# Two-layer trunk: Mamba mixer, stick-breaking attention, mixture-of-experts feed-forward, layer norms

A Trainium2 kernel in raw Bass, and a series of changes to it. Each change is traced through the code, then its result is given.

The kernel runs a Mamba mixer, then stick-breaking attention, each followed by a mixture-of-experts stage with residuals and layer norms, with one instruction stream per engine. The SP queue streams weights into a six-unit `ring`, and the first down-projection weights of each expert round into `aside`; the PE multiplies into PSUM, while ACT and DVE evacuate PSUM and do the pointwise work. One SBUF tensor, `phase`, holds 15616 fp32 columns per partition and is carved several times, so expert buffers and attention buffers share bytes. Only counted semaphores order the engines: each consumer waits for a count that its producer raises, and a weight fill into bytes already used waits until their last reader is done.

## The inputs

The reference program's inputs, by name, type and shape:

~~~text
x: float32 [1, 256, 1024]
meta_tokens: float32 [16, 1024]
mamba_w_in: float32 [1, 1024, 5152]
mamba_conv_w: float32 [1, 4, 3072]
mamba_conv_b: float32 [1, 3072]
mamba_dt_bias: float32 [1, 32]
mamba_a_log: float32 [1, 32]
mamba_d_skip: float32 [1, 32]
mamba_norm_w: float32 [1, 2048]
mamba_w_out: float32 [1, 2048, 1024]
sb_w_q: float32 [1, 1024, 1024]
sb_w_o: float32 [1, 1024, 1024]
shared_w_k: float32 [1024, 1024]
shared_w_v: float32 [1024, 1024]
ln_mix_g: float32 [2, 1024]
ln_mix_b: float32 [2, 1024]
ln_ffn_g: float32 [2, 1024]
ln_ffn_b: float32 [2, 1024]
router_w: float32 [1024, 16]
router_b: float32 [16]
moe_w_gate: float32 [2, 16, 1024, 512]
moe_w_up: float32 [2, 16, 1024, 512]
moe_w_down: float32 [2, 16, 512, 1024]
~~~

## The kernel

This version passes the check below. Parts that the changes do not touch are left out, as marked.

~~~python
from contextlib import ExitStack
import concourse.bass as bass
from concourse import mybir
F32 = mybir.dt.float32
I32 = mybir.dt.int32
ALU = mybir.AluOpType
ACT = mybir.ActivationFunctionType
AX = mybir.AxisListType
P = 128
D_MODEL = 1024
KD = D_MODEL // P
META = 16
SEQ = 256
L = META + SEQ
TILES = [(0, META), (META, P), (META + P, P)]
DEPTH = 2
ALPHA = (2.0 * DEPTH) ** 0.25
EPS = 1e-5
TOP = 40.0
HEADS = 32
HD = 64
GROUPS = 4
HPG = HEADS // GROUPS
D_INNER = HEADS * HD
KI = D_INNER // P
CONV_TILES = KI + 2 * GROUPS
CONV_W = 4
SB_HEADS = 16
N_EXP = 16
N_GRP = 4
PER_GRP = N_EXP // N_GRP
D_EXP = 512
HALF = D_EXP // 2
CAP = 64
NEVER = 1e6
PAIRS = N_EXP // 2
PICKS = PAIRS + 1
UNIT = 4096
RING = 6
WARM = dict(route=6, ranks=6, norm=6)
class Link:
    def __init__(self, eng, sem):
        self.eng, self.sem, self.n = eng, sem, 0
    def __call__(self, ins):
        self.n += 1
        ins.then_inc(self.sem, 1)
        self.eng.wait_ge(self.sem, self.n)
def build_trunk(nc, x, meta_tokens, mamba_w_in, mamba_conv_w, mamba_conv_b, mamba_dt_bias,
                mamba_a_log, mamba_d_skip, mamba_norm_w, mamba_w_out, sb_w_q, sb_w_o,
                shared_w_k, shared_w_v, ln_mix_g, ln_mix_b, ln_ffn_g, ln_ffn_b,
                router_w, router_b, moe_w_gate, moe_w_up, moe_w_down, out, stop="", step=CAP):
    cap = CAP
    MAX_ROUNDS = -(-L // step)
    ctx = ExitStack()
    with ctx:
        def sb(name, shape, dt=F32):
            return ctx.enter_context(nc.sbuf_tensor(name, shape, dt))
        def sem(name):
            return ctx.enter_context(nc.semaphore(name))
        ps = ctx.enter_context(nc.psum_tensor("ps", [P, 8, 512], F32))
# ... lines 61 to 81 left out
        alog = sb("alog", [HEADS, 1])
        rbias = sb("rbias", [N_EXP, 1])
        epsc = sb("epsc", [P, 1])
        wdt = sb("wdt", [P, KD, HEADS])
        rw = sb("rw", [P, KD, N_EXP])
        logit = sb("logit", [N_EXP, L])
        route = sb("route", [P, 12, 3 * N_EXP])
        cmpb = sb("cmpb", [P, 3, 3 * N_EXP * PER_GRP])
        lower = sb("lower", [P, PER_GRP, PER_GRP])
        higher = sb("higher", [P, PER_GRP, PER_GRP])
        rank = sb("rank", [P, 3, N_EXP + 2])
        gate = sb("gate", [P, 3, N_EXP + 2])
        rmax = sb("rmax", [P, 4])
        extra = sb("extra", [1, 1], I32)
        PHASE = 15616
        phase = sb("phase", [P, PHASE])
        def carver():
            at = [0]
            def take(*shape, rows=P):
                n = 1
                for s in shape:
                    n *= s
                assert at[0] + n <= PHASE, at[0] + n
                v = phase[0:rows, at[0]:at[0] + n]
                at[0] += n
                if len(shape) == 2:
                    v = v.rearrange("p (a b) -> p a b", a=shape[0])
                if len(shape) == 3:
                    v = v.rearrange("p (a b c) -> p a b c", a=shape[0], b=shape[1])
                return v
            return take
# ... lines 113 to 127 left out
        def squares(grp):
            return xsT[:, 4 * grp:4 * grp + 4, :]
        def rms(grp, inv):
            return bcT[:, GROUPS * inv + grp, :]
# ... lines 132 to 135 left out
        dte = sb("dte", [P, 3, HEADS])
        acum = sb("acum", [P, 3, HEADS])
        take = carver()
        sq = take(KD, L)
        xg = take(KD, 2 * cap)
        sg = take(2, HALF)
        hid = take(2, HALF)
        hidT = take(4, 2 * cap)
        ysb = take(D_MODEL)
        pick = take(3, 2 * cap)
        give = take(3, 2 * cap)
        giveT = take(L)
        stat = take(2, L)
        aside = take(2, UNIT)
        take = carver()
        kT = take(KD, L)
        qT = take(KD, SEQ)
        oT = take(KD, SEQ)
        soft = take(2, 1024)
        wts = take(2, 1024)
        kz = take(KD, 64)
        vz = take(KD, P, rows=64)
        vtok = tok
        s_const = sem("s_const")
        s_xin = sem("s_xin")
        s_par = sem("s_par")
        s_par2 = sem("s_par2")
        s_wsm = sem("s_wsm")
        s_cstep = sem("s_cstep")
        s_dve = sem("s_dve")
        s_act = sem("s_act")
        s_ready0 = sem("s_ready0")
        s_skip = sem("s_skip")
        s_rw = sem("s_rw")
        class Ring:
            def __init__(self, name):
                self.full = [sem(f"{name}_full{s}") for s in range(RING)]
        def cols(w, lo, hi):
            return w[:, lo:hi].rearrange("(k p) f -> p k f", p=P)
# ... lines 175 to 180 left out
        R_M, R_A = Ring("rm"), Ring("ra")
        BASE_M = 0
        BASE_A = 2
        def unit(base, n):
            return ring[:, (base + n) % RING, :]
        def fills(base, n):
            return 16 * (n // RING + 1)
        class Path:
            def __init__(self, tag):
                self.full = [sem(f"{tag}_full{s}") for s in range(3)]
                self.aside_full = sem(f"{tag}_aside_full")
                self.pick_ready = sem(f"{tag}_pick_ready")
                self.gathered = sem(f"{tag}_gathered")
                self.xg_ready = sem(f"{tag}_xg_ready")
                self.give_ready = sem(f"{tag}_give_ready")
                self.give_turned = sem(f"{tag}_give_turned")
                self.giveT_ready = sem(f"{tag}_giveT_ready")
                self.up_done = sem(f"{tag}_up_done")
                self.silu_done = sem(f"{tag}_silu_done")
                self.hid_ready = sem(f"{tag}_hid_ready")
                self.hid_turned = sem(f"{tag}_hid_turned")
                self.hidT_ready = sem(f"{tag}_hidT_ready")
                self.down_done = sem(f"{tag}_down_done")
                self.y_ready = sem(f"{tag}_y_ready")
                self.spread = sem(f"{tag}_spread")
                self.added = sem(f"{tag}_added")
        first_path, further_path = Path("first"), Path("further")
        FILL = 64
        SLOT_BASE = [1, 2]
        def slot_unit(layer, slot, e):
            return 2 * ((SLOT_BASE[layer] + slot) % 3) + e
        s_ranked = sem("s_ranked")
# ... lines 213 to 221 left out
        s_htok = sem("s_htok")
        htok_before = [0, 6]
        s_lnx = sem("s_lnx")
        s_lnm = sem("s_lnm")
        s_lnc = sem("s_lnc")
        s_lnq = sem("s_lnq")
        s_lnv = sem("s_lnv")
        s_lns = sem("s_lns")
        s_lnn = sem("s_lnn")
        s_ln = sem("s_ln")
        names = ("tin", "tin_e", "ptr", "ptr_e", "acr", "proj", "conv_done", "xbc", "z_read", "dtx", "dtn", "dte_e",
                 "dtea", "da_t", "daT_r", "da_r", "acp", "acs", "dte_x", "bt", "btok", "xtr", "xdt", "bc",
                 "cb", "cbm", "dd", "expd", "expc", "mt", "cs", "yps", "yadd", "xde", "stps", "stup",
                 "zsilu", "yz", "rsq", "rps", "rsd", "yn", "outp", "outr")
        m = {n: sem(f"m_{n}") for n in names}
        anames = ("kq", "kq_e", "v", "v0", "v_e", "blocks", "vz", "z", "bound", "e", "ln", "sp", "arg", "w", "o", "o_e",
                  "outp", "outr", "fin", "fin_e", "store")
        a = {n: sem(f"a_{n}") for n in anames}
        rnd_tokens = [TILES, TILES[1:]]
        C0 = [0, META]
        def tiles_of(layer):
            return [(t, o, n) for t, (o, n) in enumerate(TILES) if t >= layer]
        block = ctx.enter_context(nc.Block())
        @block.gpsimd
        def _(pool):
            g = nc.gpsimd
            for n, (t, v) in enumerate(((ident, 1.0), (upto, 1.0), (after, 1.0), (before, 1.0),
                                        (negfrom, -1.0), (lower, 1.0), (higher, 1.0), (never, -1e30))):
                g.memset(t[:], v).then_inc(s_cstep, 1)
            g.memset(negfrom0[:], 0.0).then_inc(s_cstep, 1)
            g.memset(epsc[:], EPS).then_inc(s_cstep, 1)
# ... lines 253 to 257 left out
            def select(t, op, cm, pattern):
                g.affine_select(out=t, in_=t, compare_op=op, fill=0.0, base=0, pattern=pattern,
                                channel_multiplier=cm).then_inc(s_const, 1)
# ... lines 261 to 294 left out
        def _(sp):
            def send(sem_, base, n, src):
                dst = unit(base, n)
                if len(src.shape) == 3:
                    dst = dst.rearrange("p (a b) -> p a b", a=src.shape[1])
                sp.dma_start(dst, src).then_inc(sem_, 16)
# ... lines 301 to 304 left out
            for n, src in enumerate(mamba_units):
# ... lines 306 to 320 left out
                if n >= RING:
                    sp.wait_ge(m["proj"], 1 + 4 * (n - RING + 1))
                if n >= 10:
                    dst = unit(BASE_M, n).rearrange("p (a b) -> p a b", a=KI)
                    sp.dma_start(dst, src).then_inc(R_M.full[(BASE_M + n) % RING], 16)
                else:
                    send(R_M.full[(BASE_M + n) % RING], BASE_M, n, src)
            def send_half(p, layer, slot, i, half, before=(None, None)):
                for e in range(2):
                    if before[e]:
                        sp.wait_ge(*before[e])
                    dst = ring[:, slot_unit(layer, slot, e), :].rearrange("p (k g f) -> p k g f", k=KD, g=2)
                    for g_, w in enumerate((moe_w_gate[layer], moe_w_up[layer])):
                        src = w[bass.ds(2 * i + e, 1), :, half * HALF:(half + 1) * HALF]\
                            .rearrange("o (k p) f -> p (o k) f", p=P)
                        sp.dma_start(dst[:, :, g_, :], src).then_inc(p.full[slot], 16)
            def send_down(p, layer, slot, i):
                for e in range(2):
                    at, sem_ = (aside[:, e, :], p.aside_full) if slot is None else \
                               (ring[:, slot_unit(layer, slot, e), :], p.full[slot])
                    dst = at.rearrange("p (b d) -> p b d", b=4)
                    for b2 in range(2):
                        src = moe_w_down[layer][bass.ds(2 * i + e, 1), b2 * HALF:(b2 + 1) * HALF, :]\
                            .rearrange("o (b p) d -> p (o b) d", p=P)
                        sp.dma_start(dst[:, 2 * b2:2 * b2 + 2, :], src).then_inc(sem_, 16)
            def moe_round(p, layer, q0, before):
                send_half(p, layer, 0, 0, 0, before[0:2])
                send_half(p, layer, 1, 0, 1, before[2:4])
                if before[6]:
                    sp.wait_ge(*before[6])
                send_down(p, layer, None, 0)
                send_half(p, layer, 2, 1, 0, before[4:6])
                sp.wait_ge(p.up_done, 2 * q0 + 1)
                send_down(p, layer, 0, 1)
                sp.wait_ge(p.up_done, 2 * q0 + 2)
                send_half(p, layer, 1, 1, 1)
                sp.wait_ge(p.up_done, 2 * q0 + 3)
                send_half(p, layer, 2, 2, 0)
                sp.wait_ge(p.up_done, 2 * q0 + 4)
                send_half(p, layer, 1, 2, 1)
                with sp.Fori(3, PAIRS) as i:
                    q = q0 + i
                    sp.wait_ge(p.up_done, 2 * q - 1)
                    send_half(p, layer, 2, i, 0)
                    sp.wait_ge(p.down_done, q - 1)
                    send_down(p, layer, 0, i - 1)
                    sp.wait_ge(p.up_done, 2 * q)
                    send_half(p, layer, 1, i, 1)
                sp.wait_ge(p.up_done, 2 * (q0 + PAIRS) - 1)
                send_down(p, layer, 2, PAIRS - 1)
            def moe_stream(layer, before, rounds_before):
                moe_round(first_path, layer, layer * PAIRS, before)
                sp.wait_ge(s_routed, layer + 1)
                further = sp.value_load(extra[0:1, 0:1], min_val=0, max_val=MAX_ROUNDS - 1)
                with sp.If(further > 0):
                    with sp.Fori(0, further) as rr:
                        done = sp.snap(rounds_before + rr)
                        sp.wait_ge(s_ranked, done + 1)
                        moe_round(further_path, layer, done * PAIRS, (None,) * 7)
                    sp.wait_ge(s_lnm, 2 * layer + 2)
                return further
            if stop == "mamba":
                return
            op = m["outp"]
            further = moe_stream(0, ((m["proj"], 37), (m["proj"], 41), (op, 2), (op, 4), (op, 6), (op, 8), (m["yn"], KI)), 0)
            if stop == "moe0":
                return
            pf = first_path
            free = [(pf.down_done, PAIRS - 1)] * 2 + [(pf.up_done, 2 * PAIRS)] * 2 + \
                   [(pf.down_done, PAIRS)] * 2 + [(a["kq"], 4), (a["kq"], 8)]
            for n, src in enumerate(attn_units):
                sp.wait_ge(*free[n])
                send(R_A.full[(BASE_A + n) % RING], BASE_A, n, src)
            if stop == "attn":
                return
            moe_stream(1, ((a["kq"], 12), (a["kq"], 16), (a["v0"], 1), (a["v0"], 2), (a["outp"], 4), (a["outp"], 8),
                           (a["o_e"], KD)),
                       further)
        @block.tensor
        def _(pe):
# ... lines 401 to 417 left out
            for k in range(KD):
                last = mm(ps[0:HEADS, 0, 0:L], wdt[:, k, :], hT[:, k, :], start=(k == 0), stop=(k == KD - 1))
            last.then_inc(m["proj"], 1)
            def project(n_unit, j, bank):
                w = unit(BASE_M, n_unit).rearrange("p (k f) -> p k f", k=KD)
                if j == 0:
                    pe.wait_ge(R_M.full[(BASE_M + n_unit) % RING], fills(BASE_M, n_unit))
                for k in range(KD):
                    last = mm(ps[:, bank, 0:L], w[:, k, j * P:(j + 1) * P], hT[:, k, :],
                              start=(k == 0), stop=(k == KD - 1))
                last.then_inc(m["proj"], 1)
                return last
            def stay_warm(n):
                for _ in range(n):
                    mm(ps[:, 7, 0:256], ident[:, :],
                       ident[:, :].unsqueeze(1).broadcast_to([P, 2, P]), start=True, stop=True)
            def add_mean(i, k):
                c0 = C0[i // 2]
                if i % 2 == 0:
                    pe.wait_ge(s_lnx, KD * (i // 2) + k + 1)
                ins = mm(ps[:, 0, c0:L], mean_model[:, :], rT[:, k, c0:L], start=(k == 0), stop=(k >= KD - 2),
                         skip_group_check=True)
                if k == KD - 1:
                    ins.then_inc(s_lnm, 1)
            def layer_norm(i):
                c0 = C0[i // 2]
                add_mean(i, KD - 1)
                for k in range(KD):
                    if k % 2 == 0:
                        pe.wait_ge(s_lnq, 4 * i + k // 2 + 1)
                    last = mm(ps[:, 1, c0:L], mean_model[:, :], sq[:, k, c0:L], start=(k == 0), stop=(k == KD - 1))
                last.then_inc(s_lnv, 1)
                stay_warm(WARM["norm"])
# ... lines 451 to 627 left out
            def moe_round(p, l, done):
# ... lines 629 to 638 left out
                def up(slot, fill, half):
                    pe.wait_ge(p.full[slot], FILL * fill)
                    for kk in range(KD):
                        for e in range(2):
                            w = ring[:, slot_unit(l, slot, e), :].rearrange("p (k f) -> p k f", k=KD)
                            last = mm(ps[e * 64:e * 64 + cap, half, :], xg[:, kk, e * cap:(e + 1) * cap],
                                      w[:, kk, :], start=(kk == 0), stop=(kk == KD - 1))
                    last.then_inc(p.up_done, 1)
                def turn_hidden(q, half):
                    pe.wait_ge(p.hid_ready, 2 * q + half + 1)
                    for j in range(2):
                        last = tr(ps[:, 2, j * P:(j + 1) * P], hid[:, half, j * P:(j + 1) * P], ident[:, :])
                    last.then_inc(p.hid_turned, 1)
                def turn_gates(q):
                    pe.wait_ge(p.give_ready, q + 1)
                    for t, o, n in reversed(tl):
                        last = tr(ps[:, 3, o:o + n], give[0:n, t, :], ident[0:n, 0:n])
                    last.then_inc(p.give_turned, 1)
                def down(q, slot, fill):
                    pe.wait_ge(p.hidT_ready, 2 * q + 2)
                    pe.wait_ge(p.aside_full if slot is None else p.full[slot], FILL * fill)
                    for b in range(4):
                        for dh in range(2):
# ... lines 662 to 666 left out
                    last.then_inc(p.down_done, 1)
                def spread(q, last_=False):
                    pe.wait_ge(p.giveT_ready, q + 1)
                    pe.wait_ge(p.y_ready, q + 1)
# ... lines 671 to 687 left out
                def finish_up(q, first):
                    if not first:
                        pe.wait_ge(p.added, 4 * q)
                    turn_hidden(q, 1)
                    turn_gates(q)
                def pair(i, q, first, second=False, last_=False):
                    pe.wait_ge(p.xg_ready, q + 1)
                    if first:
# ... lines 696 to 730 left out
                        moe_round(further_path, l, pe.snap(rounds_before + rr))
                return further
            if stop == "mamba":
                return
            further = moe(0, 0)
            layer_norm(1)
            if stop == "moe0":
                return
            for j in range(2 * KD):
                w = unit(BASE_A, j // 4).rearrange("p (k f) -> p k f", k=KD)
                if j % 4 == 0:
                    pe.wait_ge(R_A.full[(BASE_A + j // 4) % RING], fills(0, j // 4))
                if j >= 4:
                    pe.wait_ge(a["kq_e"], j - 3)
                c0 = 0 if j < KD else META
                for k in range(KD):
                    if j == 0:
                        pe.wait_ge(s_ln, KD + k + 1)
                    last = mm(ps[:, j % 4, c0:L], w[:, k, (j % 4) * P:(j % 4 + 1) * P], hT[:, k, c0:L],
                              start=(k == 0), stop=(k == KD - 1))
                last.then_inc(a["kq"], 1)
            def scores(j):
                b = 3 * (j % 2)
                if j >= 2:
                    pe.wait_ge(a["w"], j - 1)
                for h in range(2):
                    r_ = slice(64 * h, 64 * h + 64)
                    mm(ps[:, b + h, 0:256], kT[r_, j, META:META + P], qT[r_, j, :],
                       start=True, stop=False, skip_group_check=True)
                for h in range(2):
                    r_ = slice(64 * h, 64 * h + 64)
                    mm(ps[:, b + h, 256:384], kT[r_, j, META + P:L], qT[r_, j, P:SEQ],
                       start=False, stop=False, skip_group_check=True)
                mm(ps[0:64, b + 2, 0:256], kz[:, j, :], qT[:, j, :],
                   start=True, stop=False, skip_group_check=True).then_inc(a["z"], 1)
            for half in range(2):
                w = unit(BASE_A, 4 + half).rearrange("p (k f) -> p k f", k=KD)
                pe.wait_ge(R_A.full[(BASE_A + 4 + half) % RING], fills(0, 4 + half))
                for t, (o, n) in enumerate(TILES[1:]):
                    for k in range(KD):
                        last = mm(ps[:, 4 + 2 * half + t, :], hT[:, k, o:o + n], w[:, k, :],
                                  start=(k == 0), stop=(k == KD - 1))
                    last.then_inc(a["v"], 1)
                pe.wait_ge(a["kq_e"], 2 * KD)
                if half == 1:
                    pe.wait_ge(a["vz"], 2)
                for k in range(KD):
                    wk = w[:, k, :].rearrange("p (j h d) -> p j h d", j=4, h=2)
                    for h in range(2):
                        last = mm(ps[32 * h:32 * h + META, 3, 0:256], hT[:, k, 0:META], wk[:, :, h, :],
                                  start=(k == 0), stop=(k == KD - 1))
                last.then_inc(a["v0"], 1)
                if half == 0:
                    scores(0)
            pe.wait_ge(a["v_e"], 4)
            pe.wait_ge(a["vz"], 4)
            def log_weights(j):
                b, s_ = 3 * (j % 2), soft[:, j % 2, :]
# ... lines 789 to 791 left out
                for h in range(2):
# ... lines 793 to 799 left out
                    last = mm(ps[32 * h:32 * h + META, b + 2, 128:256], negones[:, 0:META], s2,
                              start=False, stop=True, skip_group_check=True)
                last.then_inc(a["arg"], 1)
            def values(j):
                w_ = wts[:, j % 2, :]
                o_ = ps[:, 6 + j % 2, :]
                pe.wait_ge(a["w"], j + 1)
                if j >= 2:
                    pe.wait_ge(a["o_e"], j - 1)
                mm(o_[:, 0:256], vz[:, j, :], w_[0:64, 768:1024], start=True, stop=False, skip_group_check=True)
                for h in range(2):
# ... lines 811 to 823 left out
            values(KD - 1)
            pe.wait_ge(a["o_e"], KD)
            for mt in range(KD):
                w = unit(BASE_A, 6 + mt // 4).rearrange("p (k f) -> p k f", k=KD)
                if mt % 4 == 0:
                    pe.wait_ge(R_A.full[(BASE_A + 6 + mt // 4) % RING], fills(0, 6 + mt // 4))
                if mt >= 4:
                    pe.wait_ge(s_lnx, KD + mt - 3)
# ... lines 832 to 843 left out
            for half in range(2):
                for t in (1, 2):
                    o, n = TILES[t]
                    for k in range(4):
                        pe.wait_ge(s_ln, 3 * KD + 4 * half + k + 1)
                        last = tr(ps[:, 2 + n_, k * P:(k + 1) * P], hT[:, 4 * half + k, o:o + n], ident[:, :])
                    last.then_inc(a["fin"], 1)
                    n_ += 1
        @block.scalar
        def _(act):
            sc = nc.scalar
            A = sc.activation
# ... lines 856 to 860 left out
            for g6 in range(6):
# ... lines 862 to 864 left out
                A(hT[:, 4 * half:4 * half + 4, o:o + n],
                  ps[:, g6 % 4, :].rearrange("p (k n) -> p k n", k=4)[:, :, 0:n], ACT.Copy).then_inc(m["tin_e"], 1)
            act.wait_ge(s_ready0, 32)
            A(dtv[9][:, 0:1], alog[:, :], ACT.Exp).then_inc(m["dtea"], 1)
            act.wait_ge(m["dtn"], 1)
            A(dtv[2], dtv[1], ACT.Exp).then_inc(m["dtea"], 1)
            for c in range(CONV_TILES):
                if c == 13:
                    act.wait_ge(m["acp"], 1)
                    A(acT[:, :], ps[0:HEADS, 7, 0:L], ACT.Copy).then_inc(m["acs"], 1)
                    for t, (o, n) in enumerate(TILES):
                        A(dte[0:n, t, :], ps[0:n, 6, t * 32:t * 32 + 32], ACT.Exp).then_inc(m["dte_x"], 1)
                if c == 16:
                    for t in range(2):
                        n = TILES[t][1]
                        act.wait_ge(m["bt"], t + 1)
                        A(btok[0:n, t, :], ps[0:n, 4 + t, :], ACT.Copy).then_inc(m["btok"], 1)
                act.wait_ge(m["conv_done"], c + 1)
                dst = bcT[:, c, :] if c < 8 else xsT[:, c - 8, :]
                A(dst, convw[:, c % 3, :], ACT.Silu).then_inc(m["xbc"], 1)
            zt = 0
            def z_tile():
                nonlocal zt
                if zt < KI:
                    act.wait_ge(m["proj"], 1 + CONV_TILES + zt + 1)
                    if zt == 0:
                        act.wait_ge(m["da_r"], 3)
                    A(zT[:, zt, :], ps[:, 6 + zt % 2, 0:L], ACT.Copy).then_inc(m["z_read"], 1)
                    zt += 1
            z_tile()
            for q in range(3 * GROUPS):
# ... lines 896 to 908 left out
                if q < 3:
                    z_tile()
            act.wait_ge(m["z_read"], KI)
            for grp in range(GROUPS):
                zg = zT[:, 4 * grp:4 * grp + 4, :]
# ... lines 914 to 921 left out
            def layer_norm(i):
                c0 = C0[i // 2]
                col = 16 + (i % 2) * 32 + (i // 2) * 8
                sc.preload_act_table(ACT.Sqrt)
                for quarter in range(4):
                    act.wait_ge(s_lnc, 4 * i + quarter + 1)
                    ks = slice(2 * quarter, 2 * quarter + 2)
                    A(sq[:, ks, c0:L], rT[:, ks, c0:L], ACT.Square).then_inc(s_lnq, 1)
                act.wait_ge(s_lnv, i + 1)
                A(stat[:, 0, c0:L], ps[:, 1, c0:L], ACT.Sqrt, bias=epsc[:, 0:1]).then_inc(s_lns, 1)
                for k in range(KD):
                    act.wait_ge(s_lnn, KD * i + k + 1)
                    A(hT[:, k, c0:L], rT[:, k, c0:L], ACT.Identity, scale=par2[:, col + k:col + k + 1],
                      bias=par2[:, col + 16 + k:col + 17 + k]).then_inc(s_ln, 1)
            layer_norm(0)
            def router(l):
                c0 = C0[l]
                act.wait_ge(s_router, l + 1)
                if l == 0:
                    act.wait_ge(s_rw, 32)
                A(logit[:, c0:L], ps[0:N_EXP, 2, c0:L], ACT.Identity, bias=rbias[:, 0:1]).then_inc(s_logit, 1)
                sc.preload_act_table(ACT.Exp)
                act.wait_ge(s_below, l + 1)
# ... lines 945 to 952 left out
            def moe_round(p, l, done):
                c0 = C0[l]
                def take_xg(q):
                    act.wait_ge(p.gathered, q + 1)
                    A(xg[:, 0:4, :], ps[:, 6, :].rearrange("p (k c) -> p k c", k=4)[:, :, 0:2 * cap], ACT.Copy)
                    A(xg[:, 4:8, :], ps[:, 7, :].rearrange("p (k c) -> p k c", k=4)[:, :, 0:2 * cap], ACT.Copy)\
                        .then_inc(p.xg_ready, 1)
                def silu(q, half):
                    act.wait_ge(p.up_done, 2 * q + half + 1)
                    A(sg[:, half, :], ps[:, half, 0:HALF], ACT.Silu).then_inc(p.silu_done, 1)
                def take_hidT(q, half):
                    act.wait_ge(p.hid_turned, 2 * q + half + 1)
                    A(hidT[:, 2 * half:2 * half + 2, :], ps[:, 2, 0:256].rearrange("p (a b) -> p a b", a=2), ACT.Copy)\
                        .then_inc(p.hidT_ready, 1)
                def finish(q):
                    take_hidT(q, 1)
                    act.wait_ge(p.give_turned, q + 1)
                    A(giveT[:, c0:L], ps[:, 3, c0:L], ACT.Copy).then_inc(p.giveT_ready, 1)
                    act.wait_ge(p.down_done, q + 1)
                    A(ysb.rearrange("p (a b) -> p a b", a=2), ps[:, 4:6, :], ACT.Copy).then_inc(p.y_ready, 1)
                def pair(q, first, last_):
                    silu(q, 0)
                    if not first:
                        finish(q - 1)
                    take_hidT(q, 0)
                    silu(q, 1)
                    if not last_:
                        take_xg(q + 1)
                q0 = done * PAIRS
                take_xg(q0)
                pair(q0, True, False)
                with act.Fori(1, PAIRS - 1) as i:
                    pair(q0 + i, False, False)
                qe = q0 + PAIRS - 1
                pair(qe, False, True)
                finish(qe)
            def moe(l, rounds_before):
                router(l)
                moe_round(first_path, l, l)
                act.wait_ge(s_routed, l + 1)
                further = act.value_load(extra[0:1, 0:1], min_val=0, max_val=MAX_ROUNDS - 1)
                with act.If(further > 0):
                    with act.Fori(0, further) as rr:
                        moe_round(further_path, l, act.snap(rounds_before + rr))
                return further
            if stop == "mamba":
                return
            further = moe(0, 0)
            layer_norm(1)
            if stop == "moe0":
                return
            def soft_log(j):
                act.wait_ge(a["bound"], j + 1)
                parts = (soft[:, j % 2, 0:768], soft[0:64, j % 2, 768:1024])
                for v in parts:
                    A(v, v, ACT.Exp).then_inc(a["e"], 1)
                act.wait_ge(a["e"], 2 * j + 2)
                A(parts[0], parts[0], ACT.Ln, bias=1.0)
                A(parts[1], parts[1], ACT.Ln, bias=1.0).then_inc(a["ln"], 1)
            def weights(j):
                b = 3 * (j % 2)
                act.wait_ge(a["arg"], j + 1)
                if j >= 2:
                    act.wait_ge(a["o"], j - 1)
                A(wts[:, j % 2, 0:768].rearrange("p (h q) -> p h q", h=2), ps[:, b:b + 2, 0:384], ACT.Exp)
                A(wts[0:64, j % 2, 768:1024], ps[0:64, b + 2, 0:256], ACT.Exp).then_inc(a["w"], 1)
            act.wait_ge(a["blocks"], 1)
            sc.preload_act_table_set("natural_log_exp_and_others")
            for half in range(2):
                for t in (1, 2):
                    act.wait_ge(a["v"], 2 * half + t)
                    A(vtok[:, t, 512 * half:512 * half + 512], ps[:, 3 + 2 * half + t, :], ACT.Copy).then_inc(a["v_e"], 1)
                act.wait_ge(a["v0"], half + 1)
                for h in range(2):
                    A(vz[32 * h:32 * h + META, 4 * half:4 * half + 4, 64 * h:64 * h + 64],
                      ps[32 * h:32 * h + META, 3, 0:256].rearrange("p (j d) -> p j d", j=4), ACT.Copy)\
                        .then_inc(a["vz"], 1)
                if half == 0:
                    soft_log(0)
# ... lines 1032 to 1040 left out
            for n_ in range(4):
                half, t = n_ // 2, 1 + n_ % 2
                act.wait_ge(a["fin"], n_ + 1)
                A(tok[:, t, 512 * half:512 * half + 512], ps[:, 2 + n_, :], ACT.Copy).then_inc(a["fin_e"], 1)
                act.wait_ge(a["fin_e"], n_ + 1)
                act.dma_start(out[0, (t - 1) * P:t * P, 512 * half:512 * half + 512],
# ... lines 1047 to 1049 left out
        def _(dve):
# ... lines 1051 to 1056 left out
            dve.wait_ge(s_ready0, 32)
            dve.wait_ge(m["proj"], 1)
            ts(dtv[0], ps[0:HEADS, 0, 0:L], dtb[:, 0:1], None, ALU.add).then_inc(m["dtx"], 1)
            dve.wait_ge(m["dtx"], 1)
            stt(dtv[1], dtv[0], -1.0, dtv[0], ALU.mult, ALU.min).then_inc(m["dtn"], 1)
            def conv(c):
                ct = KI + c if c < 8 else c - 8
                src, dst = ps[:, 1 + c % 3, :], convw[:, c % 3, :]
                dve.wait_ge(m["proj"], c + 2)
                if c >= 3:
                    dve.wait_ge(m["xbc"], c - 2)
# ... lines 1068 to 1134 left out
            for q in range(3 * GROUPS):
# ... lines 1136 to 1145 left out
                if q > 0:
                    dve.wait_ge(m["mt"], q)
                tt(cbm[0:n, 0:n], ps[0:n, 1, 0:n], upto[0:n, 0:n], ALU.mult).then_inc(m["cbm"], 1)
                dve.wait_ge(m["bc"], q + 1)
                if q >= 2:
# ... lines 1151 to 1181 left out
            def residual(i, done):
                c0 = C0[i // 2]
                for mt in range(KD):
                    dve.wait_ge(done, mt + 1)
                    stt(rT[:, mt, c0:L], hT[:, mt, c0:L], ALPHA, ps[:, 4 + mt % 4, c0:L], ALU.mult, ALU.add)\
                        .then_inc(s_lnx, 1)
            def layer_norm(i):
                c0 = C0[i // 2]
                n = L - c0
                dve.wait_ge(s_lnm, i + 1)
                for quarter in range(4):
                    ks = slice(2 * quarter, 2 * quarter + 2)
                    tt(rT[:, ks, c0:L], rT[:, ks, c0:L], ps[:, 0, c0:L].unsqueeze(1).broadcast_to([P, 2, n]),
                       ALU.subtract).then_inc(s_lnc, 1)
                dve.wait_ge(s_lnc, 4 * i + 4)
                dve.wait_ge(s_lns, i + 1)
                link(v.reciprocal(stat[:, 1, c0:L], stat[:, 0, c0:L]))
                for k in range(KD):
                    tt(rT[:, k, c0:L], rT[:, k, c0:L], stat[:, 1, c0:L], ALU.mult).then_inc(s_lnn, 1)
                dve.wait_ge(s_ln, KD * (i + 1))
            residual(0, m["outp"])
            layer_norm(0)
# ... lines 1204 to 1213 left out
            def router(l):
# ... lines 1215 to 1228 left out
                link(v.tensor_reduce(top, t3[0], AX.X, ALU.max))
                tt(t3[1], t3[0], top.unsqueeze(2).broadcast_to([P, 3, N_EXP]), ALU.subtract).then_inc(s_below, 1)
                dve.wait_ge(s_numer, l + 1)
                total, inv = route[:, 9, 3:6], route[:, 9, 6:9]
# ... lines 1233 to 1241 left out
                link(ts(placed, placed, 1.0, None, ALU.is_lt))
                tt(g12[8], g12[3], placed.unsqueeze(2).broadcast_to([P, 12, PER_GRP]), ALU.mult).then_inc(s_chosen, 1)
                dve.wait_ge(s_chosen, l + 1)
                link(tt(t3[7], t3[8], t3[2], ALU.mult))
# ... lines 1246 to 1255 left out
            def count_rounds(l):
                link(v.tensor_reduce(rmax[0:1, 0:1], ps[0:1, 2, 3 * N_EXP:4 * N_EXP], AX.X, ALU.max))
                link(ts(rmax[0:1, 1:2], rmax[0:1, 0:1], float(step), None, ALU.is_gt))
                for k in range(2, MAX_ROUNDS):
                    link(stt(rmax[0:1, 1:2], rmax[0:1, 0:1], float(step * k), rmax[0:1, 1:2], ALU.is_gt, ALU.add))
                v.tensor_copy(extra[0:1, 0:1], rmax[0:1, 1:2]).then_inc(s_routed, 1)
                dve.wait_ge(s_routed, l + 1)
            def moe_round(p, l, done, again):
                tl = tiles_of(l)
                c0 = C0[l]
                def make_pick(i):
                    for t, o, n in tl:
                        for k in range(2):
                            ins = ts(pick[0:n, t, k * cap:(k + 1) * cap], slots[0:n, :],
                                     rank[0:n, t, bass.ds(2 * i + k, 1)], None, ALU.is_equal)
                    ins.then_inc(p.pick_ready, 1)
                def make_give(i):
                    for t, o, n in tl:
                        for k in range(2):
                            ins = ts(give[0:n, t, k * cap:(k + 1) * cap], slots[0:n, :],
                                     rank[0:n, t, bass.ds(2 * i + k, 1)], gate[0:n, t, bass.ds(2 * i + k, 1)],
                                     ALU.is_equal, ALU.mult)
                    ins.then_inc(p.give_ready, 1)
                def make_hidden(q, half):
                    dve.wait_ge(p.silu_done, 2 * q + half + 1)
                    tt(hid[:, half, :], sg[:, half, :], ps[:, half, HALF:2 * HALF], ALU.mult)\
                        .then_inc(p.hid_ready, 1)
                def add(q):
                    for s in range(4):
                        dve.wait_ge(p.spread, 4 * q + s + 1)
                        r_ = rT[:, 2 * s:2 * s + 2, c0:L]
                        b0 = 2 if s % 2 else 4
                        tt(r_, r_, ps[:, b0:b0 + 2, c0:L], ALU.add).then_inc(p.added, 1)
                def pair(i, q, first, last_):
                    make_hidden(q, 0)
                    if not first:
                        dve.wait_ge(p.give_turned, q)
                        make_give(i)
                    if not last_:
                        dve.wait_ge(p.gathered, q + 2)
                        make_pick(i + 2)
                    make_hidden(q, 1)
                    if not first:
                        add(q - 1)
                if again:
                    ts(rank[:, :, :], rank[:, :, :], -float(step), None, ALU.add).then_inc(s_ranked, 1)
                    dve.wait_ge(s_ranked, done + 1)
                q0 = done * PAIRS
                make_pick(0)
                if not again:
                    count_rounds(l)
                make_give(0)
                dve.wait_ge(p.gathered, q0 + 1)
                make_pick(1)
                pair(0, q0, True, False)
                with dve.Fori(1, PAIRS - 1) as i:
                    pair(i, q0 + i, False, False)
                qe = q0 + PAIRS - 1
                pair(PAIRS - 1, qe, False, True)
                add(qe)
                dve.wait_ge(p.added, 4 * qe + 4)
            def moe(l, rounds_before):
                router(l)
                moe_round(first_path, l, l, False)
                further = dve.value_load(extra[0:1, 0:1], min_val=0, max_val=MAX_ROUNDS - 1)
                with dve.If(further > 0):
                    with dve.Fori(0, further) as rr:
                        moe_round(further_path, l, dve.snap(rounds_before + rr), True)
                return further
            if stop == "mamba":
                return
            further = moe(0, 0)
            layer_norm(1)
            if stop == "moe0":
                return
            v.memset(kz, 0.0)
            v.memset(vz, 0.0).then_inc(a["blocks"], 1)
            dve.wait_ge(a["blocks"], 1)
            for j in range(2 * KD):
                dve.wait_ge(a["kq"], j + 1)
                if j < KD:
                    for h in range(2):
                        r_ = slice(64 * h, 64 * h + 64)
                        v.tensor_copy(kz[r_, j, 32 * h:32 * h + META], ps[r_, j % 4, 0:META])
                    v.tensor_copy(kT[:, j, :], ps[:, j % 4, 0:L]).then_inc(a["kq_e"], 1)
                else:
                    ts(qT[:, j - KD, :], ps[:, j % 4, META:L], HD ** -0.5, None, ALU.mult).then_inc(a["kq_e"], 1)
            def bound(j):
                b, s_ = 3 * (j % 2), soft[:, j % 2, :]
                dve.wait_ge(a["z"], j + 1)
                if j >= 2:
                    dve.wait_ge(a["arg"], j - 1)
                ts(s_[:, 0:768].rearrange("p (h q) -> p h q", h=2), ps[:, b:b + 2, 0:384], TOP, None, ALU.min)
                ts(s_[0:64, 768:1024], ps[0:64, b + 2, 0:256], TOP, None, ALU.min)\
                    .then_inc(a["bound"], 1)
            def softplus(j):
                b, s_ = 3 * (j % 2), soft[:, j % 2, :]
                dve.wait_ge(a["ln"], j + 1)
                s2 = s_[:, 0:768].rearrange("p (h q) -> p h q", h=2)
                tt(s2, ps[:, b:b + 2, 0:384], s2, ALU.max)
                link(tt(s_[0:64, 768:1024], ps[0:64, b + 2, 0:256], s_[0:64, 768:1024], ALU.max))
                mask = before[:, :].unsqueeze(1).broadcast_to([P, 2, P])
                tt(s2[:, :, 0:P], s2[:, :, 0:P], mask, ALU.mult)
                tt(s2[:, :, 256:384], s2[:, :, 256:384], mask, ALU.mult).then_inc(a["sp"], 1)
            def take_o(j):
                dve.wait_ge(a["o"], j + 1)
                v.tensor_copy(oT[:, j, :], ps[:, 6 + j % 2, 0:256]).then_inc(a["o_e"], 1)
            bound(0)
            for j in range(KD):
# ... lines 1365 to 1376 left out
_INS = ["x", "meta_tokens", "mamba_w_in", "mamba_conv_w", "mamba_conv_b", "mamba_dt_bias", "mamba_a_log",
# ... lines 1378 to 1380 left out
def kernel(**inputs):
# ... lines 1382 to 1387 left out
    for name in _INS:
        a = _np.ascontiguousarray(inputs[name])
        arrays[f"in_{name}_dram"] = a
        args.append(nc.dram_tensor(f"in_{name}_dram", a.shape, _mybir.dt.from_np(a.dtype), kind="ExternalInput").ap())
    args.append(nc.dram_tensor("out_dram", (1, SEQ, D_MODEL), _mybir.dt.float32, kind="ExternalOutput").ap())
# ... lines 1393 to 1396 left out
~~~

## The check

Each version is built for the chip and then run in the instruction-level simulator with its race detector on. The run must end, and the outputs must be finite and agree with the reference within bounds. A version can fail by a data race (a PSUM bank conflict among them), a semaphore race, a deadlock, NaN or inf, wrong values, a read of memory that it has not written, or a refusal by the build. The simulator fills memory that was never written with NaN and refuses most reads of bytes that still belong to an earlier tile.

## Change 1, to the kernel above

~~~diff
--- before.py
+++ after.py
@@ -346,10 +346,10 @@
             def moe_round(p, layer, q0, before):
                 send_half(p, layer, 0, 0, 0, before[0:2])
                 send_half(p, layer, 1, 0, 1, before[2:4])
+                send_half(p, layer, 2, 1, 0, before[4:6])
                 if before[6]:
                     sp.wait_ge(*before[6])
                 send_down(p, layer, None, 0)
-                send_half(p, layer, 2, 1, 0, before[4:6])
                 sp.wait_ge(p.up_done, 2 * q0 + 1)
                 send_down(p, layer, 0, 1)
                 sp.wait_ge(p.up_done, 2 * q0 + 2)
@@ -382,7 +382,7 @@
             if stop == "mamba":
                 return
             op = m["outp"]
-            further = moe_stream(0, ((m["proj"], 37), (m["proj"], 41), (op, 2), (op, 4), (op, 6), (op, 8), (m["yn"], KI)), 0)
+            further = moe_stream(0, ((m["proj"], 37), (m["proj"], 41), (op, 2), (op, 4), (op, 6), (op, 8), (op, 8)), 0)
             if stop == "moe0":
                 return
             pf = first_path
~~~

The change issues the slot 2 `send_half` ahead of the `aside` fill in `moe_round`, and gates the layer-0 `aside` fill on `m["outp"]` instead of `m["yn"]`. Two things are to be checked: whether `m["outp"]` at 8 comes after the last use of the bytes under `aside`, and whether no wait now ahead of `send_down` depends on work that needs `aside`.

From `n >= 10` the Mamba units are viewed with `a=KI`: 16 row tiles by 256 columns, two of the eight output tiles per unit, which is why they are released at `(op, 2)` to `(op, 8)`. Each output tile sums over all 16 row tiles, so every tile counted by `m["yn"]` has been consumed before `m["outp"]` reads 8. What then remains before `moe(0, 0)` is `residual(0, m["outp"])` and `layer_norm(0)`, whose `sq` and `stat` end at column 7344, where `aside` begins. The new gate comes no earlier than the old one, and after the last use of those bytes.

Ahead of `send_down` the SP now also waits `(op, 6)` and `(op, 8)` in layer 0, and `a["outp"]` at 4 and 8 in layer 1. These projections use Mamba units 12 and 13 and attention units 6 and 7, all sent earlier on the same queue. `aside` is read only by `down` in an expert round, behind `p.aside_full`, so no wait closes a circle. Further rounds pass `(None,) * 7`. `p.full[2]` and `p.aside_full` still gain 64 per fill in unchanged order.

Verdict: it passes the check.

Result: the version passed the check.

## Change 2, to the kernel above

This one passes the check and is taken as given; some later changes start from it.

~~~diff
--- before.py
+++ after.py
@@ -234,7 +234,7 @@
                  "cb", "cbm", "dd", "expd", "expc", "mt", "cs", "yps", "yadd", "xde", "stps", "stup",
                  "zsilu", "yz", "rsq", "rps", "rsd", "yn", "outp", "outr")
         m = {n: sem(f"m_{n}") for n in names}
-        anames = ("kq", "kq_e", "v", "v0", "v_e", "blocks", "vz", "z", "bound", "e", "ln", "sp", "arg", "w", "o", "o_e",
+        anames = ("kq", "kq_e", "hhi", "hlo", "whi", "wlo", "v", "v0", "v_e", "blocks", "vz", "z", "bound", "e", "ln", "sp", "arg", "w", "o", "o_e",
                   "outp", "outr", "fin", "fin_e", "store")
         a = {n: sem(f"a_{n}") for n in anames}
         rnd_tokens = [TILES, TILES[1:]]
~~~

## Change 3, on top of change 2

~~~diff
--- before.py
+++ after.py
@@ -2,6 +2,7 @@
 import concourse.bass as bass
 from concourse import mybir
 F32 = mybir.dt.float32
+F32R = mybir.dt.float32r
 I32 = mybir.dt.int32
 ALU = mybir.AluOpType
 ACT = mybir.ActivationFunctionType
@@ -37,6 +38,7 @@
 PICKS = PAIRS + 1
 UNIT = 4096
 RING = 6
+SPLIT_FROM = 2
 WARM = dict(route=6, ranks=6, norm=6)
 class Link:
     def __init__(self, eng, sem):
@@ -94,7 +96,14 @@
         rmax = sb("rmax", [P, 4])
         extra = sb("extra", [1, 1], I32)
         PHASE = 15616
-        phase = sb("phase", [P, PHASE])
+        with nc.sbuf_tensor("phase", [P, PHASE], F32) as phase:
+            pass
+        KEPT = KD * (L + SEQ) + KD * 64 + KD * P
+        SPLIT = 2 * KD * L + 5 * KD * P
+        assert KEPT + SPLIT <= PHASE
+        sb("kept", [P, KEPT])
+        split = sb("split", [P, SPLIT], F32R)
+        rest = sb("rest", [P, PHASE - KEPT - SPLIT])
         def carver():
             at = [0]
             def take(*shape, rows=P):
@@ -148,14 +157,18 @@
         stat = take(2, L)
         aside = take(2, UNIT)
         take = carver()
-        kT = take(KD, L)
-        qT = take(KD, SEQ)
         oT = take(KD, SEQ)
         soft = take(2, 1024)
         wts = take(2, 1024)
+        take(SPLIT - KD * SEQ - 4 * 1024)
+        kT = take(KD, L)
+        qT = take(KD, SEQ)
         kz = take(KD, 64)
         vz = take(KD, P, rows=64)
         vtok = tok
+        h_high, h_low = (split[:, n * KD * L:(n + 1) * KD * L].rearrange("p (k n) -> p k n", k=KD) for n in (0, 1))
+        w_parts = split[:, 2 * KD * L:SPLIT].rearrange("p (b k n) -> p b k n", b=5, k=KD)
+        w_high, w_low = w_parts[:, 0:3], w_parts[:, 3:5]
         s_const = sem("s_const")
         s_xin = sem("s_xin")
         s_par = sem("s_par")
@@ -743,11 +756,22 @@
                 if j >= 4:
                     pe.wait_ge(a["kq_e"], j - 3)
                 c0 = 0 if j < KD else META
+                if j >= SPLIT_FROM:
+                    pe.wait_ge(a["wlo"], j - SPLIT_FROM + 1)
+                    if j == SPLIT_FROM:
+                        pe.wait_ge(a["hlo"], 2)
                 for k in range(KD):
                     if j == 0:
                         pe.wait_ge(s_ln, KD + k + 1)
-                    last = mm(ps[:, j % 4, c0:L], w[:, k, (j % 4) * P:(j % 4 + 1) * P], hT[:, k, c0:L],
-                              start=(k == 0), stop=(k == KD - 1))
+                    w_k = w[:, k, (j % 4) * P:(j % 4 + 1) * P]
+                    if j < SPLIT_FROM:
+                        last = mm(ps[:, j % 4, c0:L], w_k, hT[:, k, c0:L], start=(k == 0), stop=(k == KD - 1))
+                        continue
+                    w_hi, w_lo = w_high[:, j % 3, k, :], w_low[:, j % 2, k, :]
+                    h_hi, h_lo = h_high[:, k, c0:L], h_low[:, k, c0:L]
+                    mm(ps[:, j % 4, c0:L], w_hi, h_lo, start=(k == 0), stop=False)
+                    mm(ps[:, j % 4, c0:L], w_lo, h_hi, start=False, stop=False)
+                    last = mm(ps[:, j % 4, c0:L], w_hi, h_hi, start=False, stop=(k == KD - 1))
                 last.then_inc(a["kq"], 1)
             def scores(j):
                 b = 3 * (j % 2)
@@ -1001,6 +1025,17 @@
             layer_norm(1)
             if stop == "moe0":
                 return
+            for half in range(2):
+                ks = slice(4 * half, 4 * half + 4)
+                act.wait_ge(s_ln, KD + 4 * half + 4)
+                A(h_high[:, ks, :], hT[:, ks, :], ACT.Copy).then_inc(a["hhi"], 1)
+            for j in range(SPLIT_FROM, 2 * KD):
+                act.wait_ge(R_A.full[(BASE_A + j // 4) % RING], fills(0, j // 4))
+                if j >= SPLIT_FROM + 3:
+                    act.wait_ge(a["kq"], j - 2)
+                w = unit(BASE_A, j // 4).rearrange("p (k f) -> p k f", k=KD)
+                A(w_high[:, j % 3, :, :], w[:, :, (j % 4) * P:(j % 4 + 1) * P], ACT.Copy)\
+                    .then_inc(a["whi"], 1)
             def soft_log(j):
                 act.wait_ge(a["bound"], j + 1)
                 parts = (soft[:, j % 2, 0:768], soft[0:64, j % 2, 768:1024])
@@ -1331,6 +1366,15 @@
             v.memset(kz, 0.0)
             v.memset(vz, 0.0).then_inc(a["blocks"], 1)
             dve.wait_ge(a["blocks"], 1)
+            for half in range(2):
+                ks = slice(4 * half, 4 * half + 4)
+                dve.wait_ge(a["hhi"], half + 1)
+                tt(h_low[:, ks, :], hT[:, ks, :], h_high[:, ks, :].bitcast(F32), ALU.subtract).then_inc(a["hlo"], 1)
+            def low_weights(j):
+                dve.wait_ge(a["whi"], j - SPLIT_FROM + 1)
+                w = unit(BASE_A, j // 4).rearrange("p (k f) -> p k f", k=KD)[:, :, (j % 4) * P:(j % 4 + 1) * P]
+                tt(w_low[:, j % 2, :, :], w, w_high[:, j % 3, :, :].bitcast(F32), ALU.subtract).then_inc(a["wlo"], 1)
+            low_weights(SPLIT_FROM)
             for j in range(2 * KD):
                 dve.wait_ge(a["kq"], j + 1)
                 if j < KD:
@@ -1340,6 +1384,8 @@
                     v.tensor_copy(kT[:, j, :], ps[:, j % 4, 0:L]).then_inc(a["kq_e"], 1)
                 else:
                     ts(qT[:, j - KD, :], ps[:, j % 4, META:L], HD ** -0.5, None, ALU.mult).then_inc(a["kq_e"], 1)
+                if SPLIT_FROM < j + 2 < 2 * KD:
+                    low_weights(j + 2)
             def bound(j):
                 b, s_ = 3 * (j % 2), soft[:, j % 2, :]
                 dve.wait_ge(a["z"], j + 1)
~~~

The change projects q and k from float32r parts in `split`, allocated after `kept` over the bytes of `phase`, and carves `oT`, `soft` and `wts` ahead of `kT`, `qT`, `kz` and `vz`. Two things are to be checked: whether `w_high` and `w_low` are rewritten only after their last readers, and whether `kT`, `qT`, `kz` and `vz` share no bytes with parts of `split` still in use.

ACT rewrites a `w_high` buffer only after `a["kq"]` reaches `j - 2`, when projection `j - 3` has read it; that projection had waited for the `a["wlo"]` of `low_weights(j - 3)`, the DVE reader. `low_weights(j + 2)` follows `a["kq"]` at `j + 1`, so projection `j` has left its `w_low` buffer. Among themselves these rewrites are ordered.

`kept` takes 5760 columns, so `split` covers 5760 to 15232 and `w_low` buffer 0 covers 13184 to 14208. The carve puts 9472 columns ahead of `kT`, so `kz` covers 13696 to 14208, inside that buffer. `low_weights(SPLIT_FROM)` writes buffer 0 over the zeroed `kz`. Iteration 0 then waits only for `a["kq"]` at 1, from projection 0, which needs no `a["wlo"]`, and copies into `kz`. No DVE wait orders the copy behind the subtraction, and projection 2 is to read that buffer.

`kT`, 9472 to 11648, also covers the end of `h_low` and part of `w_high`. Its copy comes after the `kz` copies in the iteration, so the `kz` conflict is met first.

Verdict: it fails with a data race.

Result: the version failed with a data race.

~~~text
RaceCondition: Single-core race (core 0)
WRITE(phase) without proper synchronization with prior op WRITE(split) which is DVE instruction #594, but this WRITE is only synchronized with DVE instructions through #591.
Prior Instruction I-6877 : DVE TensorTensor wait:S[a_whi]>=1 out=[dt.float32r@split_set+7424:[[9472, 128], [1, 1024]]] in=[dt.float32@ring_set+8448:[[24576, 128], [512, 8], [1, 128]], dt.float32@split_set+6400:[[9472, 128], [1, 1024]]] op=AluOpType.subtract  update:S[a_wlo]++1
Current Instruction I-6879 : DVE TensorCopy wait:S[a_kq]>=1 out=[dt.float32@phase_set+13696:[[15616, 64], [1, 16]]] in=[dt.float32@ps_set:[[4096, 64], [1, 16]]] 
~~~

## Change 4, on top of change 2

~~~diff
--- before.py
+++ after.py
@@ -2,6 +2,7 @@
 import concourse.bass as bass
 from concourse import mybir
 F32 = mybir.dt.float32
+F32R = mybir.dt.float32r
 I32 = mybir.dt.int32
 ALU = mybir.AluOpType
 ACT = mybir.ActivationFunctionType
@@ -37,6 +38,7 @@
 PICKS = PAIRS + 1
 UNIT = 4096
 RING = 6
+SPLIT_FROM = 2
 WARM = dict(route=6, ranks=6, norm=6)
 class Link:
     def __init__(self, eng, sem):
@@ -94,7 +96,11 @@
         rmax = sb("rmax", [P, 4])
         extra = sb("extra", [1, 1], I32)
         PHASE = 15616
-        phase = sb("phase", [P, PHASE])
+        with nc.sbuf_tensor("phase", [P, PHASE], F32) as phase:
+            pass
+        SPLIT = 2 * KD * L + 5 * KD * P
+        split = sb("split", [P, SPLIT], F32R)
+        sb("rest", [P, PHASE - SPLIT])
         def carver():
             at = [0]
             def take(*shape, rows=P):
@@ -148,14 +154,18 @@
         stat = take(2, L)
         aside = take(2, UNIT)
         take = carver()
-        kT = take(KD, L)
-        qT = take(KD, SEQ)
         oT = take(KD, SEQ)
         soft = take(2, 1024)
         wts = take(2, 1024)
+        take(SPLIT - KD * SEQ - 4 * 1024)
+        kT = take(KD, L)
+        qT = take(KD, SEQ)
         kz = take(KD, 64)
         vz = take(KD, P, rows=64)
         vtok = tok
+        h_high, h_low = (split[:, n * KD * L:(n + 1) * KD * L].rearrange("p (k n) -> p k n", k=KD) for n in (0, 1))
+        w_parts = split[:, 2 * KD * L:SPLIT].rearrange("p (b k n) -> p b k n", b=5, k=KD)
+        w_high, w_low = w_parts[:, 0:3], w_parts[:, 3:5]
         s_const = sem("s_const")
         s_xin = sem("s_xin")
         s_par = sem("s_par")
@@ -743,11 +753,22 @@
                 if j >= 4:
                     pe.wait_ge(a["kq_e"], j - 3)
                 c0 = 0 if j < KD else META
+                if j >= SPLIT_FROM:
+                    pe.wait_ge(a["wlo"], j - SPLIT_FROM + 1)
+                    if j == SPLIT_FROM:
+                        pe.wait_ge(a["hlo"], 2)
                 for k in range(KD):
                     if j == 0:
                         pe.wait_ge(s_ln, KD + k + 1)
-                    last = mm(ps[:, j % 4, c0:L], w[:, k, (j % 4) * P:(j % 4 + 1) * P], hT[:, k, c0:L],
-                              start=(k == 0), stop=(k == KD - 1))
+                    w_k = w[:, k, (j % 4) * P:(j % 4 + 1) * P]
+                    if j < SPLIT_FROM:
+                        last = mm(ps[:, j % 4, c0:L], w_k, hT[:, k, c0:L], start=(k == 0), stop=(k == KD - 1))
+                        continue
+                    w_hi, w_lo = w_high[:, j % 3, k, :], w_low[:, j % 2, k, :]
+                    h_hi, h_lo = h_high[:, k, c0:L], h_low[:, k, c0:L]
+                    mm(ps[:, j % 4, c0:L], w_hi, h_lo, start=(k == 0), stop=False)
+                    mm(ps[:, j % 4, c0:L], w_lo, h_hi, start=False, stop=False)
+                    last = mm(ps[:, j % 4, c0:L], w_hi, h_hi, start=False, stop=(k == KD - 1))
                 last.then_inc(a["kq"], 1)
             def scores(j):
                 b = 3 * (j % 2)
@@ -1001,6 +1022,17 @@
             layer_norm(1)
             if stop == "moe0":
                 return
+            for half in range(2):
+                ks = slice(4 * half, 4 * half + 4)
+                act.wait_ge(s_ln, KD + 4 * half + 4)
+                A(h_high[:, ks, :].bitcast(F32R), hT[:, ks, :], ACT.Copy).then_inc(a["hhi"], 1)
+            for j in range(SPLIT_FROM, 2 * KD):
+                act.wait_ge(R_A.full[(BASE_A + j // 4) % RING], fills(0, j // 4))
+                if j >= SPLIT_FROM + 3:
+                    act.wait_ge(a["kq"], j - 2)
+                w = unit(BASE_A, j // 4).rearrange("p (k f) -> p k f", k=KD)
+                A(w_high[:, j % 3, :, :], w[:, :, (j % 4) * P:(j % 4 + 1) * P], ACT.Copy)\
+                    .then_inc(a["whi"], 1)
             def soft_log(j):
                 act.wait_ge(a["bound"], j + 1)
                 parts = (soft[:, j % 2, 0:768], soft[0:64, j % 2, 768:1024])
@@ -1331,6 +1363,15 @@
             v.memset(kz, 0.0)
             v.memset(vz, 0.0).then_inc(a["blocks"], 1)
             dve.wait_ge(a["blocks"], 1)
+            for half in range(2):
+                ks = slice(4 * half, 4 * half + 4)
+                dve.wait_ge(a["hhi"], half + 1)
+                tt(h_low[:, ks, :], hT[:, ks, :], h_high[:, ks, :].bitcast(F32), ALU.subtract).then_inc(a["hlo"], 1)
+            def low_weights(j):
+                dve.wait_ge(a["whi"], j - SPLIT_FROM + 1)
+                w = unit(BASE_A, j // 4).rearrange("p (k f) -> p k f", k=KD)[:, :, (j % 4) * P:(j % 4 + 1) * P]
+                tt(w_low[:, j % 2, :, :], w, w_high[:, j % 3, :, :].bitcast(F32), ALU.subtract).then_inc(a["wlo"], 1)
+            low_weights(SPLIT_FROM)
             for j in range(2 * KD):
                 dve.wait_ge(a["kq"], j + 1)
                 if j < KD:
@@ -1340,6 +1381,8 @@
                     v.tensor_copy(kT[:, j, :], ps[:, j % 4, 0:L]).then_inc(a["kq_e"], 1)
                 else:
                     ts(qT[:, j - KD, :], ps[:, j % 4, META:L], HD ** -0.5, None, ALU.mult).then_inc(a["kq_e"], 1)
+                if SPLIT_FROM < j + 2 < 2 * KD:
+                    low_weights(j + 2)
             def bound(j):
                 b, s_ = 3 * (j % 2), soft[:, j % 2, :]
                 dve.wait_ge(a["z"], j + 1)
~~~

The change projects q and k from float32r parts in `split`, allocated at the start of `phase`'s bytes, and carves `kT`, `qT`, `kz` and `vz` after a gap. Two things are to be checked: whether those four buffers lie clear of `split` while the projections run, and whether `oT`, `soft` and `wts` are first written only after the last read of the `split` bytes beneath them.

`split` is the first allocation in the bytes that `phase` released, and `SPLIT` is 4352 + 5120 = 9472, so it covers columns 0 to 9472. The carve gives 2048 columns each to `oT`, `soft` and `wts`, then 3328 to the gap, so `kT` starts at 9472 and `vz` ends at 15232, within 15616. The memsets of `kz` and `vz` and the copies into `kT` and `qT` touch no byte of `split`.

The PE reads `split` in projections 2 to 15. The DVE loop ends with `a["kq"]` at 16, and `bound(0)` writes `soft` only after it; `take_o` follows on that queue. ACT writes `wts` behind `a["arg"]`, which the PE raises after its projections, and the Trainium skill's TensorE page has matmuls complete in program order. Projection 15 also waited for the last `low_weights`. The `sq` and `stat` bytes beneath `split` were read before ACT left `layer_norm(1)`, where it waited for `s_lnv` and for all of `s_lnn`. Each projection from 2 on waits for the `a["wlo"]` that follows the ACT and DVE reads of its ring columns, so the refills gated on `a["kq"]` still come after them.

The layer-1 fill of `aside`, from column 7344, now covers `kT`, `qT`, `kz` and `vz`, while `oT`, at 0 to 2048, lies outside it. The fill waits for `a["o_e"]` at 8, and `take_o(7)` needs `values(7)`, the last reader of `vz`, whose weights come from the last `scores`, the last reader of the other three.

Verdict: it passes the check.

Result: the version passed the check.

## Change 5, on top of change 4

~~~diff
--- before.py
+++ after.py
@@ -154,14 +154,13 @@
         stat = take(2, L)
         aside = take(2, UNIT)
         take = carver()
-        oT = take(KD, SEQ)
-        soft = take(2, 1024)
-        wts = take(2, 1024)
-        take(SPLIT - KD * SEQ - 4 * 1024)
         kT = take(KD, L)
         qT = take(KD, SEQ)
         kz = take(KD, 64)
         vz = take(KD, P, rows=64)
+        oT = take(KD, SEQ)
+        soft = take(2, 1024)
+        wts = take(2, 1024)
         vtok = tok
         h_high, h_low = (split[:, n * KD * L:(n + 1) * KD * L].rearrange("p (k n) -> p k n", k=KD) for n in (0, 1))
         w_parts = split[:, 2 * KD * L:SPLIT].rearrange("p (b k n) -> p b k n", b=5, k=KD)
@@ -1025,7 +1024,7 @@
             for half in range(2):
                 ks = slice(4 * half, 4 * half + 4)
                 act.wait_ge(s_ln, KD + 4 * half + 4)
-                A(h_high[:, ks, :].bitcast(F32R), hT[:, ks, :], ACT.Copy).then_inc(a["hhi"], 1)
+                A(h_high[:, ks, :], hT[:, ks, :], ACT.Copy).then_inc(a["hhi"], 1)
             for j in range(SPLIT_FROM, 2 * KD):
                 act.wait_ge(R_A.full[(BASE_A + j // 4) % RING], fills(0, j // 4))
                 if j >= SPLIT_FROM + 3:
~~~

The change carves `kT`, `qT`, `kz` and `vz` first again, drops the gap, and removes the `bitcast(F32R)` from the write of `h_high`. Two things are to be checked: whether the `h_high` write still produces float32r values without the cast, and whether the bytes of `kT`, `qT`, `kz` and `vz` are free of `split` data still to be read when they are written.

In the version it starts from, `split` is declared `sb("split", [P, SPLIT], F32R)`, and `h_high` is a slice and rearrangement of it. The view already has the float32r type, so the removed `bitcast(F32R)` changed nothing and the write is the same.

`split` covers columns 0 to 9472, with `w_high` buffer 0 at 4352 to 5376. The carve now puts `kz` at 4224 to 4736 and `vz` at 4736 to 5760. After `layer_norm(1)` the DVE runs `v.memset(kz, 0.0)` and `v.memset(vz, 0.0)`. ACT goes from the same point through its two `h_high` copies into its weight loop: `j = 3` selects buffer 0, waits only for unit 0 of the ring, and has no `a["kq"]` wait because that begins at `j = 5`. ACT's `act.wait_ge(a["blocks"], 1)` stands after the loop. Nothing orders memset and copy, so zeros can land on weights.

`kT`, at 0 to 2176, also overwrites `h_high` while projections read it, and `oT`, at 5760 to 7808, reaches into `aside`. Those writes need projections or attention first, so the memset conflict comes earlier.

Verdict: it fails with a data race.

Result: the version failed with a data race.

~~~text
RaceCondition: Single-core race (core 0)
WRITE(split) without proper synchronization with prior op WRITE(phase) which is DVE instruction #590, but this WRITE is only synchronized with DVE instructions through #589.
Prior Instruction I-6869 : DVE Memset wait:S[s_ln]>=16 out=[dt.float32@phase_set+4224:[[15616, 128], [1, 512]]] mode=Const constant=0 
Current Instruction I-5234 : ACT Activation wait:S[ra_full2]>=16 out=[dt.float32r@split_set+4352:[[9472, 128], [1, 1024]]] in=[dt.float32@ring_set+8576:[[24576, 128], [512, 8], [1, 128]], 0, 1, 0] func=ActivationFunctionType.Copy  update:S[a_whi]++1
~~~
